# A change to a kernel

A Trainium2 kernel in raw Bass. Each change is traced through the code before it is run; then its result is given, and at the end why.

## The inputs

From the reference program:

~~~python
D_MODEL = 1024
BATCH = 1
SEQ = 512
DEPTH = 1
CHUNK = 64
Q_BLOCK = 128
MEM_LEN = 256
EPS = 1e-6
SSM_WIDTH = D_MODEL
SSM_GROUP = 16
SSM_GROUPS = SSM_WIDTH // SSM_GROUP
SSM_STATE = 64
DT_MIN = 1e-3
DT_MAX = 1e-1
DA_HEADS = 8
DA_HEAD_DIM = D_MODEL // (2 * DA_HEADS)
DA_V_DIM = 2 * DA_HEAD_DIM
DA_QK_WIDTH = DA_HEADS * 2 * DA_HEAD_DIM
DA_WIDTH = DA_HEADS * DA_V_DIM
ROPE_THETA = 10000.0
XA_HEADS = 4
XA_HEAD_DIM = D_MODEL // XA_HEADS
D_FF = 4 * D_MODEL
COL_SSM = SSM_WIDTH
COL_Q = COL_SSM + DA_QK_WIDTH
COL_K = COL_Q + DA_QK_WIDTH
COL_V = COL_K + DA_WIDTH
IN_COLS = COL_V + 2 * D_MODEL
F32 = jnp.float32
DEPTH_2 = 2
N_BRANCH = 4
BRANCH_WIDTH = D_MODEL // N_BRANCH
HEAD_DIM = 64
NSA_HEADS = BRANCH_WIDTH // HEAD_DIM
NSA_CMP_LEN = 32
NSA_CMP_STRIDE = 16
NSA_CMP_HIDDEN = 2 * HEAD_DIM
NSA_SEL_LEN = 64
NSA_N_SEL = 16
NSA_WINDOW = 512
NSA_FORCE_BONUS = 1.0e4
POOL_WINDOWS = (2, 4, 8, 16)
POOL_GROUP = BRANCH_WIDTH // len(POOL_WINDOWS)
CONV_WIDTH = 3
def setup_inputs(seed=0):
    out = dict(first_inputs(seed))
    for name, value in second_inputs(seed + 1).items():
        if name != "x":
            out[name + "_2"] = value
    return out
def setup_inputs(seed=0):
    import zlib
    import numpy as np
    out = dict(_drawn_inputs(seed))
    spreads = {}
    factors = {'b_gate': 8.0,
     'ssm_lambda_re': 64.0,
     'ssm_lambda_im': 26.776,
     'ssm_log_dt': 27.16,
     'ssm_b_re': 38.184,
     'ssm_b_im': 37.8,
     'ssm_c_re': 37.68,
     'ssm_c_im': 37.496,
     'b_glu': 8.0,
     'da_lambda_k2': 2.72,
     'fox_f_bias_2': 34.28,
     'cmp_pos_2': 7.67,
     'cmp_b1_2': 43.005,
     'cmp_b2_2': 25.975,
     'pool_scale_2': 2.956}
    for name, (base, spread) in spreads.items():
        noise = np.random.default_rng([zlib.crc32(name.encode()), seed]).standard_normal(out[name].shape)
        drawn = base * np.exp(spread * noise) if base else spread * noise
        out[name] = __import__('jax').numpy.asarray(drawn.astype(out[name].dtype))
    for name, factor in factors.items():
        out[name] = (out[name] * factor).astype(out[name].dtype)
    return out
~~~

## The kernel

This version passes the check below. Parts that the changes do not touch are left out, as marked.

~~~python
from contextlib import ExitStack
import numpy as np
import concourse.bass as bass
from concourse import mybir
F32 = mybir.dt.float32
F32R = mybir.dt.float32r
ALU = mybir.AluOpType
ACT = mybir.ActivationFunctionType
AX = mybir.AxisListType
P = 128
D = 1024
T = 512
KT = D // P
TT = T // P
# ... lines 15 to 18 left out
DH = 64
GROUPS, STATE, SSM_H = 64, 64, 16
PAIRS = GROUPS // 2
PPB = 4
STEPS4 = 4
CHUNKS = T // STEPS4
LO, HI = 16, 8
# ... lines 26 to 29 left out
NH = 4
CMP_LEN, CMP_STRIDE = 32, 16
NC = (T - CMP_LEN) // CMP_STRIDE + 1
# ... lines 33 to 42 left out
V_MIX_PRE, V_BGATE, V_BGLU, V_MIX_POST = 0, 8, 24, 32
# ... lines 44 to 49 left out
C_ID, C_SWAP, C_CMP, C_CHUNK, C_KEYS = (P * i for i in range(5))
# ... lines 51 to 56 left out
C_SUM = C_VALID + 48
C_END = C_VALID + 80
SCRATCH = 2048
def build(nc, x_in, mem_in, weights, vecs, lvecs, consts, rope1, rope2, ssm_bc,
          cmp_w1, cmp_pos, cmp_w2k, cmp_w2v, cmp_b2v, pool_w, out):
    ctx = ExitStack()
    with ctx:
        place = {"end": SCRATCH + 128}
        def sb(name, cols):
            place[name] = place["end"]
            place["end"] += -(-4 * cols // 32) * 32
            assert place["end"] <= 229344
            return nc.alloc_sbuf_tensor_at(name, [P, cols], F32, offset=place[name])
        def rounded(name, home, first, n, width=T):
            t = nc.alloc_sbuf_tensor_at(name, [P, n * width], F32R, offset=place[home] + 4 * T * first)
            return t[:, :].rearrange("p (k t) -> p k t", k=n, t=width)
# ... lines 73 to 76 left out
        def blocks(ap, n, width=T):
            return ap.rearrange("p (k t) -> p k t", k=n, t=width)
        X = blocks(sb("residual", KT * T)[:, :], KT)
        H_ = sb("normed", KT * T)
        H = blocks(H_[:, :], KT)
        SLOTS = sb("weight_slots", 4 * KT * P)
        slot = [blocks(SLOTS[:, s * KT * P:(s + 1) * KT * P], KT, P) for s in range(4)]
        U_ = sb("u_region", KT * T)
        U = blocks(U_[:, :], KT)
        R = sb("wide_region", 32 * T)
        RB = blocks(R[:, :], 32)
        R3 = sb("work_region", 16 * T)
        WB = blocks(R3[:, :], 16)
        V_ = sb("v_region", KT * T)
        TAB = sb("rope_tables", 2 * T)
        COS, SIN = TAB[:, 0:T], TAB[:, T:2 * T]
        EX_ = sb("attention_work", 11 * T)
        EX = blocks(EX_[:, :], 11)
# ... lines 95 to 101 stand in the diff
        sb("ident_room", P)
        sb("ident_swapped_room", P)
        IDENT_SW = nc.alloc_sbuf_tensor_at("ident_swapped", [P, P], F32R, offset=place["ident_swapped_room"])[:, :]
        sb("score_parts", 6 * T)
        IDENT_S = nc.alloc_sbuf_tensor_at("ident_short", [P, P], F32R, offset=place["ident_room"])[:, :]
        ones = SMALL[:, 0:1]
        VAR, R0, RT, RSTD = SMALL[:, 4:8], SMALL[:, 8:12], SMALL[:, 12:16], SMALL[:, 16:20]
        HALF = SMALL[:, 20:52]
        HVAR, HR0, HRT, HRS = (SMALL[:, 52 + 32 * i:84 + 32 * i] for i in range(4))
        NMAX, RSUM, RINV = SMALL[:, 180:184], SMALL[:, 184:188], SMALL[:, 188:192]
# ... lines 112 to 117 stand in the diff
        SS, VB, TOEP = [WB[:, 10, :], WB[:, 11, :]], [EX[:, 6, :], EX[:, 7, :]], WB[:, 14, :]
        PREP = V_[:, 2048:3072].rearrange("p (a n) -> p a n", a=32)
        RADIUS = PREP[:, 0, :]
        UC = blocks(R[:, 24 * T:32 * T], PAIRS, CHUNKS)
        LOT = V_[:, 0:1024].rearrange("p (n c i) -> p n c i", n=PAIRS, c=2)
        HIT = V_[:, 1024:1536].rearrange("p (n c j) -> p n c j", n=PAIRS, c=2)
        LAMB = V_[:, 1536:1792].rearrange("p (c n k) -> p c n k", c=2, n=PAIRS)
        LAMC = V_[:, 1792:2048].rearrange("p (c n k) -> p c n k", c=2, n=PAIRS)
        BLAM = [V_[:, 2048:2560], V_[:, 2560:3072]]
        BC = V_[:, 3072:3584].rearrange("p (n m) -> p n m", n=PPB)
        CLAM = [V_[:, 3584:4096], WB[:, 15, :]]
        def weight_parts(name, home, first):
            return [[rounded(f"{name}_{part}{i}", home, first + 4 * n + 2 * i, KT, P) for i in range(2)]
                    for n, part in enumerate(("hi", "lo"))]
        W_HEADS = weight_parts("head_weight", "wide_region", 8)
        W_MAIN = weight_parts("weight", "attention_work", 0)
        W_LAST = [W_HEADS[n] + [rounded(f"last_weight_{part}2", "score_parts", 2 * n, KT, P), third]
                  for n, (part, third) in enumerate((("hi", W_MAIN[0][1]),
                                                     ("lo", rounded("last_weight_lo3", "score_parts", 4, KT, P))))]
        W_FF = [[W_MAIN[n][0], rounded(f"ff_weight_{part}1", "work_region", 2 * n, KT, P),
                 rounded(f"ff_weight_{part}2", "work_region", 4 + 2 * n, KT, P),
                 rounded(f"ff_weight_{part}3", "score_parts", 2 * n, KT, P)] for n, part in enumerate(("hi", "lo"))]
# ... lines 140 to 147 left out
        H_HI, H_LO = rounded("h_hi", "v_region", 0, 8), rounded("h_lo", "normed", 0, 8)
# ... lines 149 to 151 left out
        W_NEXT = [[W_MAIN[n][0], side, W_MAIN[n][1], side]
                  for n, side in enumerate(rounded(f"next_weight_{part}", "score_parts", 2 * n, KT, P)
                                           for n, part in enumerate(("hi", "lo")))]
# ... lines 155 to 158 left out
        Q_HI, K_HI = (rounded(f"{n}_hi", "attention_work", 4 + i, 1)[:, 0, :] for i, n in enumerate("qk"))
# ... lines 160 to 168 left out
        SQ = WB[:, 8:16, :]
# ... lines 170 to 178 left out
        APR, APT = [EX[:, 8, :], EX[:, 9, :]], [EX[:, 10, :], WB[:, 15, :]]
        def short(name, home, first):
            return rounded(name, home, first, 1)[:, 0, :]
        VSW = WB[:, 4, :]
        NQ_HI = [short("nq_hi0", "wide_region", 8), short("nq_hi1", "work_region", 0)]
        NQ_LO = [short("nq_lo0", "wide_region", 9), short("nq_lo1", "work_region", 1)]
        KS_HI, KW_HI = short("ks_hi", "work_region", 2), short("kw_hi", "work_region", 3)
        KS_LO, KW_LO = short("ks_lo", "score_parts", 0), short("kw_lo", "score_parts", 1)
# ... lines 187 to 189 left out
        FQ_HI, FK_HI = ([short(f"f{n}_hi{i}", "work_region", o + i) for i in range(2)] for n, o in (("q", 5), ("k", 7)))
        FQ_LO, FK_LO = ([short(f"f{n}_lo{i}", "score_parts", o + i) for i in range(2)] for n, o in (("q", 2), ("k", 4)))
        FV = WB[:, 9:11, :]
        FCQ = [short("gate_q0", "work_region", 13), short("gate_q1", "work_region", 11)]
        FCK, KCVC = short("gate_k", "work_region", 12), WB[:, 13, :]
        CW = R3[:, 14 * T:15 * T]
        G12 = CW[:, 0:64].rearrange("p (t g) -> p t g", t=TT)
        HID, KCR, KC, VC, KCT = CW[:, 64:128], CW[:, 128:128 + NC], CW[:, 160:192], CW[:, 192:256], CW[:, 256:320]
        KC_HL = nc.alloc_sbuf_tensor_at("compressed_keys", [P, 64], F32R, offset=place["work_region"] + 4 * (14 * T + 320))
        KC_HI, KC_LO = KC_HL[:, 0:32], KC_HL[:, 32:64]
# ... lines 200 to 212 left out
        ML = [RB[:, 4 * i:4 * i + 4, :] for i in range(6)] + [WB[:, 8 + 4 * i:12 + 4 * i, :] for i in range(2)]
# ... lines 214 to 252 left out
        flat_ready, hid_mm, hid_ready, kv2_mm, kcr_ready, kcs_mm, kc_ready = (
            sem("flat_ready"), sem("hid_mm"), sem("hid_ready"), sem("kv2_mm"), sem("kcr_ready"),
            sem("kcs_mm"), sem("kc_ready"))
# ... lines 256 to 258 left out
        at_scores, at_max, at_exp, at_probs, at_turned, at_copied, at_pv, at_out = (
            sem("at_scores"), sem("at_max"), sem("at_exp"), sem("at_probs"), sem("at_turned"),
            sem("at_copied"), sem("at_pv"), sem("at_out"))
# ... lines 262 to 267 left out
        def gemm(pe, quad, s, hi, lo, width=T, stage=None, part=range(KT), parts=W_MAIN, own_bank=False):
            if part[0] == 0:
                pe.wait_ge(w_lo[s], quad + 1)
                if not own_bank:
                    bank_free(pe, quad, s)
            to = bank[s % 2][:, 0:width]
            w_h, w_l = parts[0][s % len(parts[0])], parts[1][s % len(parts[1])]
            for k in part:
                if stage is not None:
                    pe.wait_ge(lo_ready, stage + (k + 1))
                pe.matmul(to, w_h[:, k, :], hi[:, k, 0:width], start=(k == 0), stop=False)
                pe.matmul(to, w_h[:, k, :], lo[:, k, 0:width], start=False, stop=False)
                mm = pe.matmul(to, w_l[:, k, :], hi[:, k, 0:width], start=False, stop=(k == KT - 1))
            if part[-1] == KT - 1:
                mm.then_inc(mm_done[s], 1)
        def turn_values(pe, quad, s, n, src, to, tiles=TT):
# ... lines 284 to 287 left out
        def both(pe, quad, hi, lo, stage, width=T):
# ... lines 289 to 298 left out
        def weight_lo(eng, quad, s, parts=W_MAIN):
            eng.wait_ge(w_hi[s], quad + 1)
            at = s % len(parts[0])
# ... lines 302 to 314 left out
        def squares(act, src, width=T, to=SQ):
            for k in range(KT):
                act.activation(to[:, k, 0:width], src[:, k, 0:width], ACT.Square).then_inc(sq_ready, 1)
# ... lines 318 to 369 left out
        def norm_split(dve, n, stage, t, hi, lo, src, gain, width=T):
            dve.wait_ge(bc_ready, n + 1)
            for k in range(KT + 2):
                if k < KT:
                    dve.scalar_tensor_tensor(t[:, k, 0:width], src[:, k, 0:width], gain[:, k:k + 1],
                                             bank[7][:, 0:width], ALU.mult, ALU.mult).then_inc(t_ready, 1)
# ... lines 376 to 409 left out
        def copy_out(act, quad, s, dst, scale=1.0):
            act.wait_ge(mm_done[s], quad + 1)
            act.activation(dst, bank[s % 2][:, 0:dst.shape[-1]], ACT.Copy, scale=scale).then_inc(evac_done[s], 1)
# ... lines 413 to 419 left out
            return VEC[:, col:col + n]
        def head_column(ap, b, j):
            return ap[:, TT * b + j:TT * b + j + 1] if isinstance(b, int) else ap[:, bass.ds(TT * b + j, 1)]
        def heads(eng, body):
            body(0, False)
# ... lines 425 to 433 stand in the diff
            for c in (1, 3):
                sp.dma_start(X[:, 2 * c:2 * c + 2, :], x_in[:, 2 * c:2 * c + 2, :]).then_inc(x_loaded[c], 16)
            for s in range(4):
                sp.dma_start(slot[s], weights[s]).then_inc(w_full[s], 16)
            with sp.Fori(1, Q_END) as quad:
# ... lines 439 to 448 left out
        def _(pe):
# ... lines 450 to 456 left out
            for quad in range(Q_U, Q_HEAD + 1):
                for s in range(4):
                    gemm(pe, quad, s, H1_HI, H1_LO, T, S_H0 if quad == 0 and s == 0 else None, parts=W_HEADS)
            def head_values(hd, src=VT_H):
                pe.wait_ge(hv_ready, hd + 1)
                for t in range(TT):
                    mm = pe.transpose(bank[1][:, t * P:(t + 1) * P], src[:, t * P:(t + 1) * P], ident)
# ... lines 464 to 469 left out
            def da_score(b, j):
# ... lines 471 to 474 left out
                halves = [slice(DH * c, DH * c + DH) for c in range(2)]
# ... lines 476 to 523 left out
            def s5_out(b):
                pe.wait_ge(within_copied, b + 1)
                for q in range(PPB):
                    at = slice(q * P, (q + 1) * P)
                    pe.matmul(bank[2][:, at], TOEP[:, at], chunk(UC, b, q), start=(q == 0), stop=False)
                pe.wait_ge(ss_ready, b + 1)
                for q in range(PPB):
                    at = slice(q * P, (q + 1) * P)
# ... lines 532 to 600 left out
            def memory_values(h, s):
                pe.wait_ge(w_lo[s], Q_VX + h + 1)
                w_h, w_l = (W_FF[n][s].rearrange("p k t -> p (k t)") for n in range(2))
                for k in (2 * s, 2 * s + 1):
                    at = slice(T * (k % 2), T * (k % 2) + T)
                    for t in range(2):
                        to, rows = bank[((2, 3), (5, 1))[h][t]][:, :], slice(t * P, (t + 1) * P)
# ... lines 608 to 709 left out
            for L in range(LAYERS):
# ... lines 711 to 769 left out
                gemm(pe, q0 + 1, 3, H_HI, H_LO)
                for s in range(4):
                    gemm(pe, q0 + 2, s, H_HI, H_LO)
                    if s == 3:
                        turn_values(pe, q0 + 2, 2, L * 3 + 1, VT[1], bank[7])
                for s in range(4):
                    gemm(pe, q0 + 3, s, H_HI, H_LO)
# ... lines 777 to 782 left out
                halves = [slice(0, 64), slice(64, P)]
                for l in range(CMP_LEN):
                    half, at = divmod(l, CMP_LEN // 2)
                    to = slice(32 * (l % 4), 32 * (l % 4) + 32)
                    for c, rows in enumerate(halves):
                        mm = pe.matmul(bank[6 + c][to, 0:P], FLAT[half][rows, at, :], W1[rows, l, :],
                                       start=(l < 4), stop=(l >= CMP_LEN - 4))
                mm.then_inc(hid_mm, 1)
                gemm(pe, q0 + 4, 0, H_HI, H_LO)
                pe.wait_ge(hid_copied, L + 1)
                for c in range(2):
                    mm = pe.matmul(bank[6][:, 256 + 32 * c:256 + 32 * c + NC], HID_PARTS[c], CON[:, C_SUM:C_SUM + NC],
                                   start=True, stop=True)
                mm.then_inc(hid_sum, 1)
                gemm(pe, q0 + 4, 1, H_HI, H_LO)
                pe.wait_ge(hid_ready, L + 1)
                pe.matmul(bank[6][:, 64:64 + NC], W2K, HID[:, 0:NC], start=True, stop=True)
                pe.matmul(bank[6][0:NC, 128:192], HID[:, 32:32 + NC], W2V, start=True, stop=False)
                pe.matmul(bank[6][0:NC, 128:192], ONE_ROW[:, 0:NC], B2V, start=False, stop=True).then_inc(kv2_mm, 1)
                gemm(pe, q0 + 4, 2, H_HI, H_LO)
                pe.wait_ge(kcr_ready, L + 1)
                pe.matmul(bank[6][:, 96:96 + NC], CON[:, C_SWAP:C_SWAP + P], KCR, start=True, stop=True).then_inc(kcs_mm, 1)
                pe.wait_ge(pooled_ready, L + 1)
                pe.wait_ge(sw_used, L + 1)
                for i in range(2):
                    mm = pe.matmul(bank[2 + i][:, :], PW[:, i, :], RB[:, 16 + i, :], start=True, stop=True)
                mm.then_inc(pool_mm, 1)
                gemm(pe, q0 + 4, 3, H_HI, H_LO)
# ... lines 811 to 875 stand in the diff
                pe.wait_ge(lo_ready, SL * L + (S_L2 + S_OBR + KT))
                for ob in range(KT):
                    s, quad = ob % 4, q0 + (15 + ob // 4)
                    pe.wait_ge(w_lo[s], quad + 1)
                    bank_free(pe, quad, s)
                    w_h, w_l = W_MAIN[0][s % 2], W_MAIN[1][s % 2]
                    for i in range(NBR):
                        for k in (2 * i, 2 * i + 1):
                            to = bank[4 * (ob % 2) + i][:, :]
                            pe.matmul(to, w_h[:, k, :], OBR_HI[:, k, :], start=(k == 2 * i), stop=False)
                            pe.matmul(to, w_h[:, k, :], OBR_LO[:, k, :], start=False, stop=False)
                            mm = pe.matmul(to, w_l[:, k, :], OBR_HI[:, k, :], start=False,
# ... lines 888 to 894 left out
        def _(act):
            act.dma_start(VEC[:, :], vecs).then_inc(consts_in, 16)
            act.dma_start(CON[:, :], consts).then_inc(consts_in, 16)
# ... lines 898 to 904 left out
            act.sem_inc(at_exp, 2)
            act.sem_inc(at_copied, 2)
            act.sem_inc(at_out, 2)
# ... lines 908 to 913 left out
            act.activation(IDENT_S, ident, ACT.Copy)
            for rows, own, other in ((slice(0, 64), slice(0, 64), slice(64, P)), (slice(64, P), slice(64, P), slice(0, 64))):
                act.activation(IDENT_SW[rows, own], ident[rows, other], ACT.Copy)
                act.activation(IDENT_SW[rows, other], ident[rows, own], ACT.Copy)
            act.activation(CHUNK, CON[:, C_CHUNK:C_CHUNK + P], ACT.Copy).then_inc(masks_ready, 1)
            act.activation(PREP[:, 1, :], vec(V_LDT, PAIRS), ACT.Exp).then_inc(prep_dt, 1)
            act.wait_ge(lam_sum, 1)
            act.activation(LAME, bank[5][:, 0:2], ACT.Exp).then_inc(lam_exp, 1)
            for k in range(KT):
                round_hi(act, S_H0, k, H1_HI[:, k, :], X[:, k, :])
            for blk in range(KT):
                if blk == 1:
                    act.wait_ge(prep_arg, 1)
                    act.activation(RADIUS, PREP[:, 2, :], ACT.Exp).then_inc(prep_exp, 1)
# ... lines 928 to 938 left out
            def gate_b(blk):
                s = blk % 4
                act.wait_ge(mm_done[s], Q_GB + blk // 4 + 1)
                act.activation(RB[:, 8 + blk, :], bank[s % 2][:, :], ACT.Identity,
                               bias=column(V_BGATE + 8 + blk)).then_inc(evac_done[s], 1)
            def head_evac(hd, s):
# ... lines 945 to 947 left out
                if s < 2:
                    raw, swapped = ((QRAW, QSW), (KRAW, KSW))[s]
                    scale = DH ** -0.5 if s == 0 else 1.0
# ... lines 951 to 956 left out
                    act.activation(raw, bank[s][:, :], ACT.Copy, scale=scale).then_inc(evac_done[s], 1)
                elif s == 2:
                    act.activation(one(RB, hd), bank[0][:, :], ACT.Identity,
                                   bias=column(hd + V_BGATE)).then_inc(evac_done[s], 1)
# ... lines 961 to 974 left out
            def da_exponent(b, j, c):
                act.wait_ge(da_max, 8 * b + 2 * j + c + 1)
                at = 2 * (j % 2) + c
                total = RSUM[:, at:at + 1] if c else head_column(HSUM, b, j)
                act.activation(PR[c][:, 0:(j + 1) * P], bank[4 + c][:, 0:(j + 1) * P], ACT.Exp,
                               bias=NMAX[:, at:at + 1], accum_out=total).then_inc(da_exp, 1)
# ... lines 981 to 984 left out
            def head_out(b):
                act.wait_ge(da_pv, 4 * b + 6)
                for j in range(TT):
                    at = slice(j * P, (j + 1) * P)
# ... lines 989 to 1002 left out
            def s5_copy_within(b):
                act.wait_ge(within_done, b + 1)
                to, src = blocks(TOEP, PPB, P), blocks(bank[7][:, :], PPB, P)
# ... lines 1006 to 1015 left out
            def head_body(b, last):
                first = isinstance(b, int) and b == 0
# ... lines 1018 to 1078 left out
            for k in range(KT):
# ... lines 1080 to 1082 left out
                act.activation(YSG_HI[:, k, :], U[:, k, :], ACT.Gelu_apprx_tanh).then_inc(hi_ready, 1)
                act.activation(U[:, k, :], U[:, k, :], ACT.Gelu_apprx_tanh).then_inc(t_ready, 1)
# ... lines 1085 to 1087 left out
            for blk in range(KT):
# ... lines 1089 to 1096 left out
                act.activation(PAIR[blk % 2], bank[s % 2][:, :], ACT.Sigmoid,
                               bias=column(V_BGLU + blk)).then_inc(evac_done[s], 1)
                if blk < 4:
                    for h in (2 * s, 2 * s + 1):
                        act.wait_ge(head_turned, h + 1)
                        act.activation(YA_HI[:, h, :], bank[2 + h % 4][:, :], ACT.Copy, scale=HN08).then_inc(hi_ready, 1)
# ... lines 1103 to 1143 left out
            def squares_of_residual(k):
                act.wait_ge(x_ready, k + 1)
                if k in (0, KT - 1):
                    to = SQ[:, k, :]
                else:
                    to = bank[2 + k % 2][:, :]
                    if k >= 3:
                        act.wait_ge(sq_part, k - 2)
                act.activation(to, X[:, k, :], ACT.Square).then_inc(sq_ready, 1)
# ... lines 1153 to 1177 left out
            def xa_exponent(i):
# ... lines 1179 to 1181 left out
                at = i % 4
                act.activation(XP[at], bank[at][:, 0:MEM], ACT.Exp, bias=NMAX[:, at:at + 1],
                               accum_out=RSUM[:, at:at + 1]).then_inc(xa_exp, 1)
            def xa_copy(i):
# ... lines 1186 to 1188 left out
                act.activation(APT[i % 2][:, 0:MEM], bank[4 + i % 2][:, 0:MEM], ACT.Copy).then_inc(xa_copied, 1)
# ... lines 1190 to 1221 left out
            for k in range(KT):
                act.wait_ge(x_ready, KT + (k + 1))
                act.activation(H_HI[:, k, :], X[:, k, :], ACT.Copy, scale=column(V_FF_PRE + k)).then_inc(hi_ready, 1)
# ... lines 1225 to 1256 left out
            def scaled_hi(k):
                act.activation(T_HI[:, k, :], X[:, k, :], ACT.Copy,
                               scale=LVEC[:, L_NORM + k:L_NORM + k + 1]).then_inc(hi_ready, 1)
# ... lines 1260 to 1276 left out
            for L in range(LAYERS):
# ... lines 1278 to 1291 left out
                def store(quad, s, dst, scale=1.0):
                    ahead(act, quad, s)
                    copy_out(act, quad, s, dst, scale)
# ... lines 1295 to 1297 left out
                act.activation(FZ, bank[1][:, :], ACT.Identity,
                               bias=LVEC[:, L_FBIAS:L_FBIAS + 1]).then_inc(evac_done[1], 1)
# ... lines 1300 to 1306 left out
                def round_out(quad, s, hi, scale=1.0):
                    ahead(act, quad, s)
                    act.wait_ge(mm_done[s], quad + 1)
                    act.activation(hi, bank[s % 2][:, :], ACT.Copy, scale=scale).then_inc(f_hi, 1)
                round_out(q0 + 1, 2, FQ_HI[0], 64 ** -0.5)
                act.wait_ge(g_turned, L + 1)
                act.activation(G12[:, :, 0:12], bank[4][:, :].rearrange("p (t g) -> p t g", t=TT)[:, :, 16:28],
                               ACT.Sigmoid).then_inc(f_log, 1)
                round_out(q0 + 1, 3, FQ_HI[1], 64 ** -0.5)
                round_out(q0 + 2, 0, FK_HI[0])
                act.wait_ge(nq_sum, L + 1)
                for i in range(2):
                    act.activation(NQ_HI[i], NQ_SUM[:, i, :], ACT.Copy)
                act.activation(KS_HI, KS_SUM, ACT.Copy)
                act.activation(KW_HI, KW_SUM, ACT.Copy).then_inc(nq_hi, 1)
                round_out(q0 + 2, 1, FK_HI[1])
                store(q0 + 2, 2, VT[1])
                store(q0 + 2, 3, VT[0])
                store_values(L * 3 + 1, bank[7][:, :], FV[:, 0, :])
                for s in range(4):
                    store(q0 + 3, s, RB[:, s, :])
                    if s == 0:
                        store_values(L * 3 + 2, bank[6][:, :], FV[:, 1, :])
# ... lines 1330 to 1333 left out
                store(q0 + 4, 0, RB[:, 4, :])
                act.wait_ge(hid_sum, L + 1)
                for c in range(2):
                    op = act.activation(HID[:, 32 * c:32 * c + NC], bank[6][:, 256 + 32 * c:256 + 32 * c + NC], ACT.Silu,
                                        bias=LVEC[:, L_B1 + c:L_B1 + c + 1])
                op.then_inc(hid_ready, 1)
                store(q0 + 4, 1, RB[:, 5, :])
                act.wait_ge(kv2_mm, L + 1)
                act.activation(VC[0:NC, :], bank[6][0:NC, 128:192], ACT.Copy)
                act.activation(KCR, bank[6][:, 64:64 + NC], ACT.Identity,
                               bias=LVEC[:, L_B2K:L_B2K + 1]).then_inc(kcr_ready, 1)
                store(q0 + 4, 2, RB[:, 6, :])
                act.wait_ge(kc_sum, L + 1)
                act.activation(KC_HI, KC, ACT.Copy).then_inc(kc_hi, 1)
                act.wait_ge(pool_mm, L + 1)
                for c in range(2):
                    op = act.activation(OBR[:, 2 + c, :], bank[2 + c][:, :], ACT.Copy,
# ... lines 1351 to 1387 stand in the diff
                                   ACT.Silu).then_inc(silu_done, 1)
                for n in range(FILL, 40):
                    s, quad = n % 4, q0 + (5 + n // 4)
                    ahead(act, quad, s)
                    act.wait_ge(mm_done[s], quad + 1)
                    act.activation(ML[n // 4 - 2][:, s, :], bank[s % 2][:, :], ACT.Sigmoid).then_inc(evac_done[s], 1)
                    m = n - FILL
                    for k in (2 * m, 2 * m + 1) if m < 4 else ():
                        round_hi(act, stages + S_OBR, k, OBR_HI[:, k, :], OBR[:, k, :])
                    if m >= 2:
                        group = ML[m - 2]
                        act.activation(group, group, ACT.Sigmoid).then_inc(sig_ready, 1)
# ... lines 1400 to 1405 left out
                for blk in range(KT):
# ... lines 1407 to 1409 left out
                    elif blk == KT - 1 and L + 1 < LAYERS:
# ... lines 1411 to 1421 left out
        def _(dve):
            dve.memset(SMALL[:, 0:4], 1.0)
# ... lines 1424 to 1517 left out
            def s5_gen(b, into_state):
# ... lines 1519 to 1526 left out
                first, lam, out = ((0, LAMC, CLAM), (2, LAMB, BLAM))[into_state]
# ... lines 1528 to 1534 left out
                for g in range(2):
                    rows, cols = slice(64 * g, 64 * g + 64), slice(16 * g, 16 * g + 16)
# ... lines 1537 to 1545 left out
            def s5_table(b):
                def part(tab, c):
# ... lines 1548 to 1550 left out
                wide = [P, PPB, HI, LO]
                hi = [part(HIT, c).rearrange("p n (j i) -> p n j i", i=1).to_broadcast(wide) for c in range(2)]
                lo = [part(LOT, c).rearrange("p n (j i) -> p n j i", j=1).to_broadcast(wide) for c in range(2)]
                to = [x.rearrange("p (n j i) -> p n j i", n=PPB, j=HI) for x in (*ROT, TMP[0], TMP[1])]
# ... lines 1555 to 1577 left out
            def masked_negated(scores, mask, least):
                return dve.tensor_tensor_reduce(scores, scores, mask, -1.0, -MASKED * 2.0, ALU.add, ALU.min, least)
            def key_mask(j):
                return CON[:, C_KEYS + (TT - 1 - j) * P:C_KEYS + T]
            def da_row_max(b, j, c):
                dve.wait_ge(da_scores, 8 * b + 2 * j + c + 1)
                at = 2 * (j % 2) + c
# ... lines 1585 to 1607 left out
            def s5_scan(b):
                for q in range(PPB):
                    at = slice(q * P, (q + 1) * P)
# ... lines 1611 to 1676 left out
            def glu(blk):
                s = blk % 4
                dve.wait_ge(evac_done[s], Q_GLU + blk // 4 + 1)
                dve.tensor_tensor(U[:, blk, :], PAIR[blk % 2], U[:, blk, :], ALU.mult).then_inc(ys_ready, 1)
# ... lines 1681 to 1751 left out
            for i in range(XH * TT + 4):
                if i < XH * TT:
                    at = i % 4
# ... lines 1755 to 1759 left out
                if 1 <= i <= XH * TT:
                    at = (i - 1) % 4
# ... lines 1762 to 1764 left out
                    dve.tensor_scalar(XP[at], XP[at], RINV[:, at:at + 1], None, ALU.mult).then_inc(xa_probs, 1)
# ... lines 1766 to 1771 left out
            for k in range(KT + 2):
# ... lines 1773 to 1780 left out
                if k >= 2:
                    dve.wait_ge(hi_ready, S_HF + (k - 1))
                    dve.scalar_tensor_tensor(H_LO[:, k - 2, :], X[:, k - 2, :], column(V_FF_PRE + (k - 2)),
                                             H_HI[:, k - 2, :].bitcast(F32), ALU.mult, ALU.subtract).then_inc(lo_ready, 1)
# ... lines 1785 to 1846 left out
            for L in range(LAYERS):
# ... lines 1848 to 1904 left out
                dve.tensor_tensor(KW_LO, KW_SUM, KW_HI.bitcast(F32), ALU.subtract).then_inc(nq_ready, 1)
# ... lines 1906 to 1931 left out
                for i in range(2):
# ... lines 1933 to 1946 left out
                    for rows, s in ((slice(0, 64), PB), (slice(64, 128), PA)):
                        dve.scalar_tensor_tensor(RB[rows, 16 + i, 16:T], s[rows, 32:528], CON[rows, C_W + i:C_W + i + 1],
                                                 u[rows, 16:T], ALU.mult, ALU.subtract)
                        dve.tensor_tensor(s[rows, 16:32], s[rows, 16:32], CON[rows, C_INV + 16 * i:C_INV + 16 * i + 16],
                                          ALU.mult)
                    dve.drain()
                    for rows, s in ((slice(0, 64), PB), (slice(64, 128), PA)):
                        dve.tensor_tensor(RB[rows, 16 + i, 0:16], s[rows, 16:32], u[rows, 0:16], ALU.subtract)
# ... lines 1955 to 1957 left out
                ends = slice(CMP_LEN - 1, T, CMP_STRIDE)
                dve.tensor_tensor(KCT[:, 0:NC], KCR, COS[:, ends], ALU.mult)
                dve.tensor_tensor(KCT[:, 32:32 + NC], bank[6][:, 96:96 + NC], SIN[:, ends], ALU.mult)
                dve.drain()
                dve.tensor_tensor(KC[:, 0:NC], KCT[:, 0:NC], KCT[:, 32:32 + NC], ALU.add).then_inc(kc_sum, 1)
                dve.wait_ge(kc_hi, L + 1)
                dve.tensor_tensor(KC_LO, KC, KC_HI.bitcast(F32), ALU.subtract).then_inc(kc_ready, 1)
                def convolve(i, step):
                    if i == 0 and step == 0:
                        for s in range(4):
                            dve.wait_ge(evac_done[s], q0 + 5)
                    if step == 0:
                        dve.tensor_tensor(CP[:, 2:514], CC[:, i, :], CX[:, i, :], ALU.mult)
                    elif step <= 3:
                        tap = step - 1
                        w = LVEC[:, L_CONV + 2 * tap + i:L_CONV + 2 * tap + i + 1]
                        if tap == 0:
                            dve.tensor_scalar(OBR[:, 4 + i, :], CP[:, 0:T], w, None, ALU.mult)
                        else:
                            dve.scalar_tensor_tensor(OBR[:, 4 + i, :], CP[:, tap:tap + T], w, OBR[:, 4 + i, :],
                                                     ALU.mult, ALU.add)
                    else:
                        dve.tensor_tensor(OBR[:, 4 + i, :], OBR[:, 4 + i, :], CB[:, i, :], ALU.mult)
                    dve.drain()
# ... lines 1982 to 2008 stand in the diff
                        dve.wait_ge(silu_done, L * 2 + (k // 4 + 1))
                        dve.tensor_tensor(OBR[:, k, :], OBR[:, k, :], U[:, k, :], ALU.mult).then_inc(t_ready, 1)
                    if k >= 2:
                        rest_lo(dve, stages + S_OBR, k - 2, OBR_LO[:, k - 2, :], OBR[:, k - 2, :], OBR_HI[:, k - 2, :])
                for ob in range(KT + 1):
                    if ob < KT:
                        s, quad = ob % 4, q0 + (15 + ob // 4)
                        ml = ML[ob]
# ... lines 2017 to 2052 left out
        def _(pool):
# ... lines 2054 to 2056 left out
            pool.sem_inc(at_turned, 2)
            pool.sem_inc(at_pv, 2)
# ... lines 2059 to 2099 left out
            def head_power(half):
                at = slice(16 * half, 16 * half + 16)
                pool.tensor_tensor(HR0[:, at], HVAR[:, at], HALF[:, at], ALU.pow).then_inc(hpow_ready, 1)
# ... lines 2103 to 2166 left out
def tables():
# ... lines 2168 to 2192 left out
    con[:, C_SUM:C_SUM + NC] = np.tile(np.eye(32, NC, dtype=f), (4, 1))
# ... lines 2194 to 2199 left out
    for blk in range(2):
        for half in range(2):
            w = (2, 4, 8, 16)[2 * blk + half]
            rows = slice(64 * half, 64 * half + 64)
# ... lines 2204 to 2211 left out
def kernel(x, mem, norm_mix_pre, w_in, b_gate, ssm_lambda_re, ssm_lambda_im, ssm_log_dt,
# ... lines 2213 to 2236 left out
    small = [-1] * P
# ... lines 2238 to 2267 left out
    for c, (b, cc) in enumerate(((ssm_b_re, ssm_c_re), (ssm_b_im, ssm_c_im))):
# ... lines 2269 to 2271 left out
        for g in range(2):
            rows = slice(64 * g, 64 * g + 64)
# ... lines 2274 to 2311 left out
~~~

## The check

Each version is built for the chip and then run in the instruction-level simulator with its race detector on. The run must end, and the outputs must be finite and agree with the reference within bounds. A version can fail by a data race, a semaphore race, a deadlock, NaN or inf, wrong values, a read of memory that it has not written, or a refusal by the build. The simulator fills memory that was never written with NaN and refuses most reads of bytes that still belong to an earlier tile. The race detector takes semaphore waits and drains, with what follows from them, as order. Queue order serves between TensorE's matmuls and transposes, except in the row-tile case below; on another engine it does not order a compute instruction's write after an earlier compute instruction's read, whatever the distance. It also counts as data races, when nothing orders them, two engines on one PSUM bank and 32-partition quadrant, reads included; two matmuls from different row tiles of one tiling mode into one bank and quadrant; and two Pool instructions in which different Q7 cores both read or both write the same 16 partitions, the cores being counted from each operand's start partition. A wait on an engine's compute instruction covers its earlier compute instructions. Most reads of SBUF or PSUM bytes last written under another tensor's name are refused, padding included.

## Change 1, to the kernel above

~~~diff
--- before.py
+++ after.py
@@ -95,7 +95,7 @@
         VEC = sb("vectors", V_END)
         LVEC = sb("layer_vectors", L_END)
         CON = sb("constants", C_END)
-        SMALL = sb("small", 304)
+        SMALL = sb("small", 320)
         RAD4 = sb("chunk_radius", PAIRS)
         ident = CON[:, C_ID:C_ID + P]
         CHUNK = nc.alloc_sbuf_tensor_at("chunk_short", [P, P], F32R, offset=place["constants"] + 4 * C_CHUNK)[:, :]
@@ -112,6 +112,7 @@
         LAMP, LAME, NLAM, HN08 = SMALL[:, 192:194], SMALL[:, 194:196], SMALL[:, 196:197], SMALL[:, 197:198]
         ONE_ROW = SMALL[0:1, 200:232]
         HSUM, HSQ = SMALL[:, 240:272], SMALL[:, 272:304]
+        AT_MAX, AT_SUM, AT_INV = SMALL[:, 232:240], SMALL[:, 304:312], SMALL[:, 312:320]
         bank = [ctx.enter_context(nc.psum_tensor(f"bank{i}", [P, T], F32)) for i in range(8)]
         TMP = [WB[:, i, :] for i in range(4)]
         ROT = [WB[:, 6, :], WB[:, 7, :]]
@@ -425,9 +426,29 @@
             with eng.Fori(1, HEADS - 1) as b:
                 body(b, False)
             body(HEADS - 1, True)
-        STEPS = [(m, j, kind) for m in range(NH // 2) for j in range(TT) for kind in ("slc", "win", "cmp", "fox")]
-        NS = len(STEPS)
-        FILL = NS
+        FILL = 32
+        GROUPS = [[("slc", 0), ("win", 0), ("fox", 0)], [("slc", 1), ("win", 1)], [("fox", 1), ("cmp", 0), ("cmp", 1)],
+                  [("slc", 2), ("cmp", 2)], [("win", 2), ("cmp", 3)], [("fox", 2)], [("slc", 3)], [("win", 3)], [("fox", 3)]]
+        SLOTS_TAKEN = [3, 2, 2, 2, 2, 1, 2, 1, 1]
+        NB, NS = 2 * len(GROUPS), 2 * sum(len(g) for g in GROUPS)
+        BATCHES, STARTS, EXPS = [], {}, {n: [] for n in range(FILL)}
+        for m in range(NH // 2):
+            begun = set()
+            for group, taken in zip(GROUPS, SLOTS_TAKEN):
+                n = sum(SLOTS_TAKEN) * m + sum(SLOTS_TAKEN[:len(BATCHES) - len(GROUPS) * m])
+                units, at, to = [], 0, 0
+                for kind, j in group:
+                    wide = NC if kind == "cmp" else (j + 1) * P
+                    first = (kind == "fox") not in begun
+                    begun.add(kind == "fox")
+                    units.append((m, j, kind, at, to, wide, first))
+                    at, to = at + (32 if kind == "cmp" else wide), to + (P if kind == "cmp" else wide)
+                STARTS[n] = len(BATCHES)
+                for k in range(len(units)):
+                    EXPS[n + k * taken // len(units)].append((len(BATCHES), k))
+                BATCHES.append(units)
+        FIRST_UNIT = [sum(len(b) for b in BATCHES[:i]) for i in range(NB)]
+        assert NS == 32 and len(EXPS) == FILL and sum(SLOTS_TAKEN) * 2 == FILL
         block = ctx.enter_context(nc.Block())
         @block.sync
         def _(sp):
@@ -811,65 +832,68 @@
                 pe.wait_ge(nq_ready, L + 1)
                 pe.wait_ge(f_ready, L + 1)
                 pe.wait_ge(pool_out, L + 1)
-                def score(i):
-                    m, j, kind = STEPS[i]
-                    pe.wait_ge(at_exp, 2 * NS * L + (2 * i + 2))
-                    if i == 2:
-                        pe.wait_ge(kc_ready, L + 1)
-                    q_hi, q_lo = (FQ_HI, FQ_LO) if kind == "fox" else (NQ_HI, NQ_LO)
-                    k_hi, k_lo = {"slc": (KS_HI, KS_LO), "win": (KW_HI, KW_LO), "cmp": (KC_HI, KC_LO),
-                                  "fox": (FK_HI[m], FK_LO[m])}[kind]
-                    q = slice(j * P, (j + 1) * P)
-                    width = 32 if kind == "cmp" else (j + 1) * P
-                    products = [(q_hi[m], k_hi), (q_lo[m], k_hi), (q_hi[m], k_lo)]
-                    if kind == "fox":
-                        products.append((FCQ[m], FCK))
-                    for n, (queries, keys) in enumerate(products):
-                        for c, rows in enumerate(halves):
-                            mm = pe.matmul(bank[2 + c][:, 0:width], queries[rows, q], keys[rows, 0:width],
-                                           start=(n == 0), stop=(n == len(products) - 1))
-                            if n == len(products) - 1:
-                                mm.then_inc(at_scores, 1)
-                def turn(i):
-                    m, j, kind = STEPS[i]
-                    pe.wait_ge(at_copied, 2 * NS * L + (2 * i + 2))
-                    for c in range(2):
-                        pe.wait_ge(at_probs, 2 * NS * L + (2 * i + c + 1))
-                        to = bank[4 + c]
+                def score(b):
+                    pe.wait_ge(at_exp, 2 * NS * L + 2 * FIRST_UNIT[b] + 2)
+                    for m, j, kind, at, _, wide, _ in BATCHES[b]:
                         if kind == "cmp":
-                            mm = pe.transpose(to[0:NC, 0:P], APR[c][:, 0:NC], ident)
-                        else:
-                            for t in range(j + 1):
-                                mm = pe.transpose(to[:, t * P:(t + 1) * P], APR[c][:, t * P:(t + 1) * P], ident)
-                        mm.then_inc(at_turned, 1)
-                def values(i):
-                    m, j, kind = STEPS[i]
-                    if j == 0 and kind in ("slc", "fox"):
-                        pe.wait_ge(at_out, 4 * L + (2 * m + (kind == "fox") + 1))
-                    pe.wait_ge(at_copied, 2 * NS * L + (2 * i + 4))
-                    to = bank[7 if kind == "fox" else 6]
-                    for t in range(1 if kind == "cmp" else j + 1):
-                        for c, rows in enumerate(halves):
+                            pe.wait_ge(kc_ready, L + 1)
+                        q_hi, q_lo = (FQ_HI, FQ_LO) if kind == "fox" else (NQ_HI, NQ_LO)
+                        k_hi, k_lo = {"slc": (KS_HI, KS_LO), "win": (KW_HI, KW_LO), "cmp": (KC_HI, KC_LO),
+                                      "fox": (FK_HI[m], FK_LO[m])}[kind]
+                        q = slice(j * P, (j + 1) * P)
+                        width = 32 if kind == "cmp" else wide
+                        products = [(q_hi[m], k_hi), (q_lo[m], k_hi), (q_hi[m], k_lo)]
+                        if kind == "fox":
+                            products.append((FCQ[m], FCK))
+                        for n, (queries, keys) in enumerate(products):
+                            for c, rows in enumerate(halves):
+                                mm = pe.matmul(bank[2 + c][:, at:at + width], queries[rows, q], keys[rows, 0:width],
+                                               start=(n == 0), stop=(n == len(products) - 1))
+                                if n == len(products) - 1 and (kind, j) == GROUPS[b % len(GROUPS)][-1]:
+                                    mm.then_inc(at_scores, 1)
+                def turn(b):
+                    pe.wait_ge(at_copied, 2 * NB * L + (2 * b + 2))
+                    for u, (m, j, kind, at, to, wide, _) in enumerate(BATCHES[b]):
+                        for c in range(2):
+                            pe.wait_ge(at_probs, 2 * (NS * L + FIRST_UNIT[b] + u) + (c + 1))
                             if kind == "cmp":
-                                v, p = VC[0:NC, :], APT[c][0:NC, 0:P]
+                                mm = pe.transpose(bank[4 + c][0:NC, to:to + P], APR[c][:, at:at + NC], ident)
                             else:
-                                p = APT[c][:, t * P:(t + 1) * P]
-                                o = t * P + {"slc": 0, "win": 64, "fox": 64 * c}[kind]
-                                v = FV[:, m, o:o + 64] if kind == "fox" else VSW[:, o:o + 64]
-                            mm = pe.matmul(to[rows, j * P:(j + 1) * P], v, p, start=(kind in ("slc", "fox") and t == 0),
-                                           stop=(kind == "cmp" or kind == "fox" and t == j))
-                            if kind == "cmp" or t == j:
-                                mm.then_inc(at_pv, 1)
-                for i in range(NS + 1):
-                    if i < NS:
-                        score(i)
-                        gemm(pe, q0 + (5 + i // 4), i % 4, H_HI, H_LO, part=range(0, KT // 2))
-                    if i:
-                        turn(i - 1)
-                    if i < NS:
-                        gemm(pe, q0 + (5 + i // 4), i % 4, H_HI, H_LO, part=range(KT // 2, KT))
-                    if i:
-                        values(i - 1)
+                                for o in range(0, wide, P):
+                                    mm = pe.transpose(bank[4 + c][:, to + o:to + o + P], APR[c][:, at + o:at + o + P], ident)
+                            if u == len(BATCHES[b]) - 1:
+                                mm.then_inc(at_turned, 1)
+                def values(b):
+                    pe.wait_ge(at_copied, 2 * NB * L + (2 * b + 4))
+                    for u, (m, j, kind, _, to, wide, first) in enumerate(BATCHES[b]):
+                        if j == 0 and kind in ("slc", "fox"):
+                            pe.wait_ge(at_out, 4 * L + (2 * m + (kind == "fox") + 1))
+                        out = bank[7 if kind == "fox" else 6]
+                        for t in range(1 if kind == "cmp" else j + 1):
+                            last = kind == "cmp" or t == j
+                            for c, rows in enumerate(halves):
+                                if kind == "cmp":
+                                    v, p = VC[0:NC, :], APT[c][0:NC, to:to + P]
+                                else:
+                                    p = APT[c][:, to + t * P:to + (t + 1) * P]
+                                    o = t * P + {"slc": 0, "win": 64, "fox": 64 * c}[kind]
+                                    v = FV[:, m, o:o + 64] if kind == "fox" else VSW[:, o:o + 64]
+                                mm = pe.matmul(out[rows, j * P:(j + 1) * P], v, p, start=(first and t == 0),
+                                               stop=(last and (kind, j) in (("fox", TT - 1), ("win", TT - 1))))
+                                if last and u == len(BATCHES[b]) - 1:
+                                    mm.then_inc(at_pv, 1)
+                for n in range(FILL + 1):
+                    b = NB if n == FILL else STARTS[n] if n in STARTS else None
+                    if n < FILL:
+                        if b is not None:
+                            score(b)
+                        gemm(pe, q0 + (5 + n // 4), n % 4, H_HI, H_LO, part=range(0, KT // 2))
+                    if b:
+                        turn(b - 1)
+                    if n < FILL:
+                        gemm(pe, q0 + (5 + n // 4), n % 4, H_HI, H_LO, part=range(KT // 2, KT))
+                    if b:
+                        values(b - 1)
                 for n in range(FILL, 40):
                     gemm(pe, q0 + (5 + n // 4), n % 4, H_HI, H_LO)
                 pe.wait_ge(evac_done[3], q0 + 15)
@@ -1351,37 +1375,45 @@
                                         scale=LVEC[:, L_POOL + c:L_POOL + c + 1])
                 op.then_inc(pool_out, 1)
                 store(q0 + 4, 3, RB[:, 7, :])
-                def exponent(i):
-                    m, j, kind = STEPS[i]
-                    width = NC if kind == "cmp" else (j + 1) * P
+                def exponent(b, u):
+                    m, j, kind, at, _, wide, _ = BATCHES[b][u]
                     for c in range(2):
-                        act.wait_ge(at_max, 2 * NS * L + (2 * i + c + 1))
-                        act.wait_ge(at_turned, 2 * NS * L + (2 * i + c + 1))
-                        act.activation(APR[c][:, 0:width], bank[2 + c][:, 0:width], ACT.Exp, bias=NMAX[:, c:c + 1],
-                                       scale=-1.0, accum_out=RSUM[:, c:c + 1]).then_inc(at_exp, 1)
-                def turned_copy(i):
-                    m, j, kind = STEPS[i]
-                    rows, width = (slice(0, NC), P) if kind == "cmp" else (slice(0, P), (j + 1) * P)
-                    act.wait_ge(at_pv, 2 * NS * L + (2 * i + 2))
+                        x = 2 * u + c
+                        act.wait_ge(at_max, 2 * (NB * L + b) + (c + 1))
+                        act.wait_ge(at_turned, 2 * NB * L + (2 * b + c + 1))
+                        act.activation(APR[c][:, at:at + wide], bank[2 + c][:, at:at + wide], ACT.Exp,
+                                       bias=AT_MAX[:, x:x + 1], scale=-1.0,
+                                       accum_out=AT_SUM[:, x:x + 1]).then_inc(at_exp, 1)
+                def turned_copy(b):
+                    small = sum(unit[2] == "cmp" for unit in BATCHES[b])
+                    wide = sum(unit[5] for unit in BATCHES[b] if unit[2] != "cmp")
+                    act.wait_ge(at_pv, 2 * NB * L + (2 * b + 2))
                     for c in range(2):
-                        act.wait_ge(at_turned, 2 * NS * L + (2 * i + c + 3))
-                        act.activation(APT[c][rows, 0:width], bank[4 + c][rows, 0:width], ACT.Copy).then_inc(at_copied, 1)
+                        act.wait_ge(at_turned, 2 * NB * L + (2 * b + c + 3))
+                        op = act.activation(APT[c][:, 0:wide], bank[4 + c][:, 0:wide], ACT.Copy)
+                        if small:
+                            op = act.activation(APT[c][0:NC, wide:wide + small * P],
+                                                bank[4 + c][0:NC, wide:wide + small * P], ACT.Copy)
+                        op.then_inc(at_copied, 1)
                 def pair_out(m):
-                    act.wait_ge(at_pv, 2 * NS * L + (NS * (m + 1) + 2))
+                    act.wait_ge(at_pv, 2 * NB * L + (NB * (m + 1) + 2))
                     act.activation(OBR[:, m, :], bank[6][:, :], ACT.Copy).then_inc(at_out, 1)
                     act.activation(OBR[:, 6 + m, :], bank[7][:, :], ACT.Copy).then_inc(at_out, 1)
-                for i in range(NS + 2):
-                    if i in (NS // 2 + 1, NS + 1):
-                        pair_out(i // (NS // 2) - 1)
-                    if 1 <= i <= NS:
-                        turned_copy(i - 1)
-                    if i < NS:
-                        exponent(i)
-                        if i == 8:
+                for n in range(FILL + 2):
+                    if n in (FILL // 2 + 1, FILL + 1):
+                        pair_out(n // (FILL // 2) - 1)
+                    if n == FILL:
+                        turned_copy(NB - 1)
+                    elif STARTS[n] if n in STARTS else 0:
+                        turned_copy(STARTS[n] - 1)
+                    if n < FILL:
+                        for b, u in EXPS[n]:
+                            exponent(b, u)
+                        if n == 8:
                             act.wait_ge(conv_out, L + 1)
                             if L + 1 < LAYERS:
                                 act.dma_start(LVEC[:, :], lvecs[L + 1]).then_inc(lvec_in, 16)
-                        store(q0 + (5 + i // 4), i % 4, U[:, i, :] if i < 8 else ML[i // 4 - 2][:, i % 4, :])
+                        store(q0 + (5 + n // 4), n % 4, U[:, n, :] if n < 8 else ML[n // 4 - 2][:, n % 4, :])
                 act.drain()
                 for i in range(2):
                     act.activation(U_[:, 4 * i * T:4 * (i + 1) * T], U_[:, 4 * i * T:4 * (i + 1) * T],
@@ -1982,27 +2014,33 @@
                     if i == 1 and step == 4:
                         dve.wait_ge(pool_mm, L + 1)
                         dve.sem_inc(conv_out, 1)
-                for i in range(NS):
-                    m, j, kind = STEPS[i]
-                    width = NC if kind == "cmp" else (j + 1) * P
-                    for c in range(2):
-                        dve.wait_ge(at_scores, 2 * NS * L + (2 * i + c + 1))
-                        mask = CON[:, C_CMP + 32 * j:C_CMP + 32 * j + NC] if kind == "cmp" else key_mask(j)
-                        masked_negated(bank[2 + c][:, 0:width], mask, NMAX[:, c:c + 1]).then_inc(at_max, 1)
-                    for c in range(2):
-                        dve.wait_ge(at_exp, 2 * NS * L + (2 * i + c + 3))
-                        dve.reciprocal(RINV[:, c:c + 1], RSUM[:, c:c + 1])
-                        dve.drain()
-                        pr = APR[c][:, 0:width]
-                        if kind == "fox":
-                            op = dve.tensor_scalar(pr, pr, RINV[:, c:c + 1], None, ALU.mult)
-                        else:
-                            g = NH * ("cmp", "slc", "win").index(kind) + 2 * m + c
-                            op = dve.tensor_scalar(pr, pr, RINV[:, c:c + 1], G12[:, j, g:g + 1], ALU.mult, ALU.mult)
-                        op.then_inc(at_probs, 1)
-                    if i < 5:
-                        for n in (2 * i, 2 * i + 1):
-                            convolve(n // 5, n % 5)
+                for n in range(FILL):
+                    if n in STARTS:
+                        b = STARTS[n]
+                        for c in range(2):
+                            dve.wait_ge(at_scores, 2 * (NB * L + b) + (c + 1))
+                            for u, (m, j, kind, at, _, wide, _) in enumerate(BATCHES[b]):
+                                x = 2 * u + c
+                                mask = CON[:, C_CMP + 32 * j:C_CMP + 32 * j + NC] if kind == "cmp" else key_mask(j)
+                                op = masked_negated(bank[2 + c][:, at:at + wide], mask, AT_MAX[:, x:x + 1])
+                            op.then_inc(at_max, 1)
+                    for b, u in EXPS[n]:
+                        m, j, kind, at, _, wide, _ = BATCHES[b][u]
+                        for c in range(2):
+                            x = 2 * u + c
+                            dve.wait_ge(at_exp, 2 * (NS * L + FIRST_UNIT[b] + u) + (c + 3))
+                            dve.reciprocal(AT_INV[:, x:x + 1], AT_SUM[:, x:x + 1])
+                            dve.drain()
+                            pr = APR[c][:, at:at + wide]
+                            if kind == "fox":
+                                op = dve.tensor_scalar(pr, pr, AT_INV[:, x:x + 1], None, ALU.mult)
+                            else:
+                                g = NH * ("cmp", "slc", "win").index(kind) + 2 * m + c
+                                op = dve.tensor_scalar(pr, pr, AT_INV[:, x:x + 1], G12[:, j, g:g + 1], ALU.mult, ALU.mult)
+                            op.then_inc(at_probs, 1)
+                    if n < 5:
+                        for i in (2 * n, 2 * n + 1):
+                            convolve(i // 5, i % 5)
                 dve.wait_ge(at_out, 4 * L + 6)
                 for k in range(KT + 2):
                     if k < KT:
~~~

### Trace

1. Hunks in order.
 - `SMALL` grows from 304 to 320 columns.
 - `AT_MAX` 232:240, `AT_SUM` 304:312 and `AT_INV` 312:320 are named.
 - `STEPS` gives way to `GROUPS`, `SLOTS_TAKEN`, `BATCHES`, `STARTS`, `EXPS` and `FIRST_UNIT`; `FILL = 32`.
 - PE `score`, `turn` and `values` work per batch on banks 2/3, 4/5 and 6/7, with `at_scores`, `at_turned` and `at_pv` counted per batch.
 - ACT `exponent` is per unit, `turned_copy` per batch, `pair_out` with new counts.
 - DVE takes maxima per batch and probabilities per unit; convolutions stay in the first five slots.

2. Schedule tables. The sum of `SLOTS_TAKEN` is 16, so starts for m=0 are 0,3,5,7,9,11,12,14,15 and for m=1 the same plus 16. Group lengths 3,2,3,2,2,1,1,1,1 sum to 16, so NS=32 and NB=18, and the assert holds. `EXPS`: batch 0 units fall in slots 0,1,2; batch 2 units in 5,5,6; batch 3 in 7,8. Every unit lands before the next start.

3. Does a batch fit a bank of 512 columns? Batch 0: 3·128=384. Batch 1: 256+256=512. Batch 2: fox1 0:256, cmp0 at=256, cmp1 at=288 (scores end at 320), `to` 256 and 384, ending at 512. Batches 3 and 4: 384, then cmp at 384 with `to` 384:512. All fit. `turned_copy` takes `0:wide` and then `[0:NC, wide:...]`; cmp units always come last, so `wide` equals their first `to`. Rows 31:128 of the cmp columns, which no transpose writes, are not read.

4. Score bits. Each unit issues its own start=True in bank 2+c while earlier units share that bank. The PSUM page of the Trainium skill says the start clears bits, not data. Each earlier unit has finished all its products by then, so its sums stay. Rows 0:64 always feed bank 2 and rows 64:128 bank 3, so no two row tiles meet in one bank.

5. Output bits in bank 6, now with one start per pair m. The order is slc0, win0, slc1, win1, cmp0, cmp1, slc2, cmp2, win2, cmp3, slc3, win3. The start comes at slc0 t=0 for each c, clearing that column half's quadrants over the whole bank. slc1 on columns 128:256 finds clear bits and overwrites, win1 adds, cmp1 adds. Bank 7 starts at fox0; fox1 to fox3 overwrite first and then add. `begun` is reset for m=1. Old starts at every slc j would now be harmful only if a j were still open, and the new code has none. Columns 0:384 never see a stop; the skill says `last_mm` has no observable effect. Sums are right.

6. `at_scores` and `at_max`: two each per batch. The PE increment is on the last product of the group's final (kind, j), c=0 then c=1; `b % 9` names the right group in both pairs. DVE waits for 2(18L+b)+c+1, and its `op.then_inc(at_max)` sits on the last unit of that c. ACT waits for the same count. When c=0 fires, bank 2 is complete and PE is only in bank 3. DVE on bank 3 with ACT on bank 2 is no collision.

7. `at_exp`: initial 2, two per unit. `score(b)` waits for 2·FIRST_UNIT[b]+2, all earlier units. For b=3, FIRST_UNIT=8 gives 18, reached after unit 7. DVE waits for 2(FIRST+u)+c+3; first unit c=0 gives 3. Last of layer 0: 2·31+1+3=66=2+64. The count agrees.

8. `at_turned`: initial 2. `exponent(b)` waits for 2b+c+1; `turn(b-1)` leaves 2b+1 and then 2b+2, so APR is free. The copy waits for 2b+c+3, which `turn(b)` gives. The c=0 increment is on the last unit, after every bank 4 transpose. `at_copied`: `turn(b)` needs 2b+2, `values(b)` needs 2b+4. `at_pv`: `turned_copy(b)` needs 2b+2, met after `values(b-1)`. `at_probs` is per unit and unchanged in form.

9. Can the small statistics be overwritten early? AT_MAX for batch b is written after `at_scores`, which PE gives only after all earlier exps, so ACT has read it. AT_SUM is rewritten after `at_max(b)`, and DVE issued that after the reciprocals of b-1; a wait covers earlier instructions. AT_INV is reused on DVE alone: in single-unit batches 5 and 6, x=0 is read, then x=1's reciprocal and `dve.drain()` run, then x=0 is written. x=1 has x=0's drain between likewise. For reciprocal to scaling, the drain stands between.

10. Does the loop hang? Slot 16: PE `score(9)` needs exps through slot 15; the half gemm follows; `turn(8)` needs probabilities from DVE slot 15 and copies of 7 from ACT slot 15. ACT slot 16 does `turned_copy(8)`, the exponent of batch 9, and the store of 16, whose second half PE reaches after `turn(8)`. `values(8)` then runs. `pair_out(0)` in slot 17 needs at_pv 20, which is 2+9·2. `values(9)` comes in slot 19 and waits for at_out 3 and 4, which `pair_out(0)` gives. End: n=32 does `turn(17)` and `values(17)`, ACT n=32 copies 17, and n=33 waits for 2·18+2=38. Slot 0: b=0 is falsy, so no `turn(-1)`. ACT's wait for `conv_out` in slot 8 has DVE's convolutions in slots 0 to 4 ahead. No cycle.

11. Aliases. NQ_HI[0] and NQ_LO[0] are RB 8 and 9, which stores 16 and 17 overwrite as ML[2]. The last m=0 score is in slot 15, and store 16 waits on a later PE matmul. RB 0:7 are rewritten from slot 8, after `conv_out`.

12. Old readers of bank 6 against `values(0)` in slot 3: DVE reads columns 96:127 before `kc_sum`, ACT waits for `kc_sum` before its copies, and `values(0)` waits on those copies. `kc_ready` now guards batch 2, the first with cmp. VC was written by ACT earlier in that same chain.

13. Space grows by 64 bytes; V_END, L_END and C_VALID are not printed, so the total cannot be formed. `GROUPS` becomes local to `build`, shadowing the 64; printed lines of `build` use PAIRS and PPB, never `GROUPS`, before or after. Omitted lines are not guessed at. Columns 232:240 have no other printed name.

14. The riskiest new access is the accumulation in banks 6 and 7 under one start per pair; `first = (kind == "fox") not in begun` with disjoint columns closes it. The next is AT_INV reuse, closed by the drains. Remaining doubt sits in the shadowed name, the unprinted space total and the unstopped columns. The forecast is a pass.

Verdict before the run: it passes the check (chance of passing: 80 in 100).

### Result

The version passed the check. It also gave the right result on a Trainium2 chip.

## Why change 1 passed

A near version failed with a data race:

~~~text
PsumBankConflict: PSUM bank conflict (core 0): DVE READ(bank2) and the earlier PE WRITE(bank2) both use PSUM bank 2, partitions 0-31, and nothing orders them: the earlier instruction is PE instruction #5822 and engine DVE is only synchronized with PE instructions through #5808.
Prior Instruction I-5270 :  PE Matmult out=[dt.float32@bank2_set+256:[[512, 128], [1, 128]]] in=[dt.float32r@gate_k_139_set:[[512, 64], [1, 128]], dt.float32r@gate_q0_137_set:[[512, 64], [1, 128]]] start_tensor_calc=False stop_tensor_calc=True tile_size=(64, 128) tile_position=(0, 0)  update:S[at_scores]++1
[cut]
~~~

From that version to this one (the hunks that bear on the fault; 2 others are left out):

~~~diff
--- before.py
+++ after.py
@@ -850,5 +850,5 @@
                                 mm = pe.matmul(bank[2 + c][:, at:at + width], queries[rows, q], keys[rows, 0:width],
                                                start=(n == 0), stop=(n == len(products) - 1))
-                                if n == len(products) - 1:
+                                if n == len(products) - 1 and (kind, j) == GROUPS[b % len(GROUPS)][-1]:
                                     mm.then_inc(at_scores, 1)
                 def turn(b):
@@ -1384,5 +1380,5 @@
                     for c in range(2):
                         x = 2 * u + c
-                        act.wait_ge(at_max, 2 * (NS * L + FIRST_UNIT[b] + u) + (c + 1))
+                        act.wait_ge(at_max, 2 * (NB * L + b) + (c + 1))
                         act.wait_ge(at_turned, 2 * NB * L + (2 * b + c + 1))
                         act.activation(APR[c][:, at:at + wide], bank[2 + c][:, at:at + wide], ACT.Exp,
@@ -2022,10 +2018,11 @@
                     if n in STARTS:
                         b = STARTS[n]
-                        for u, (m, j, kind, at, _, wide, _) in enumerate(BATCHES[b]):
-                            for c in range(2):
+                        for c in range(2):
+                            dve.wait_ge(at_scores, 2 * (NB * L + b) + (c + 1))
+                            for u, (m, j, kind, at, _, wide, _) in enumerate(BATCHES[b]):
                                 x = 2 * u + c
-                                dve.wait_ge(at_scores, 2 * (NS * L + FIRST_UNIT[b] + u) + (c + 1))
                                 mask = CON[:, C_CMP + 32 * j:C_CMP + 32 * j + NC] if kind == "cmp" else key_mask(j)
-                                masked_negated(bank[2 + c][:, at:at + wide], mask, AT_MAX[:, x:x + 1]).then_inc(at_max, 1)
+                                op = masked_negated(bank[2 + c][:, at:at + wide], mask, AT_MAX[:, x:x + 1])
+                            op.then_inc(at_max, 1)
                     for b, u in EXPS[n]:
                         m, j, kind, at, _, wide, _ = BATCHES[b][u]
~~~

The easiest place to break was banks 2 and 3, where one batch now packs up to three units.

In the near version PE incremented `at_scores` after each unit, and DVE waited on `FIRST_UNIT[b] + u`. The message shows a PE matmul of `gate_k`/`gate_q0` at `bank2_set+256`, the fox unit of a batch whose `at` is 256: the first group, after slc and win. DVE was synchronized only through #5808, and nothing ordered its read after #5822's write to the bank. The gap of 14 fits a wait on slc's c=0 product: in printed matmul order that is the 5th and fox's last c=0 product the 19th. The DVE read is therefore likely slc's `masked_negated`.

The rule is in the stated check and the message, and the Trainium skill's PSUM page agrees: two engines may not share a bank and quadrant when nothing orders them, even at disjoint columns.

The passing version increments only when `(kind, j) == GROUPS[b % len(GROUPS)][-1]`. DVE waits for `2 * (NB * L + b) + (c + 1)`, so bank 2+c is complete before any read. One `op.then_inc(at_max, 1)` per c, with ACT's matching wait, keeps ACT from reading while DVE still computes maxima there. The next `score` waits for all earlier exponents through `at_exp`.

The trace in hindsight. Step 6 decided it: the increment sits on the batch's last product, so "bank 2 is complete and PE is only in bank 3". Step 7 closes the return path through `at_exp`. Step 5's "the new code has none" holds if it means such starts; read as open j's it would be false, since j=0 is still open at slc1 until cmp0 comes in the next batch. Step 14 ranks the shared start in banks 6 and 7 as riskiest; the near run stopped instead at the bank rule that step 6 closes. Step 5 is still apt: with `first` keyed by j, the start of slc1 would on the chip clear the bits before cmp0, which would then overwrite slc0 plus win0. The result settles step 13's open space total and shadowed `GROUPS`, which rested on left-out lines, and step 14's doubt about unstopped columns. The chip's right result is reported separately from the simulator pass.

To carry over. When several score units are packed into one PSUM bank, check that the producer signals after the last write to that bank, and that each reader on another engine waits for that whole-bank count rather than its own columns' count.
